# A change to a kernel

A Trainium2 kernel in raw Bass. Each change is traced through the code before it is run; then its result is given, and at the end why.

## The inputs

From the reference program:

~~~python
D_MODEL = 1024
BATCH = 1
SEQ = 1024
DEPTH = 1
CHUNK = 64
Q_BLOCK = 128
HEAD_DIM = 64
A_HEADS = 4
A_VDIM = 2 * HEAD_DIM
B_HEADS = 8
B_LEFT_CHUNKS = 8
B_BAND = (B_LEFT_CHUNKS + 1) * CHUNK
B_REL_CLIP = 128
C_HEADS = 8
T5_BUCKETS = 32
T5_MAX_DIST = 2048
N_BRANCH = 3
A_QK_W = A_HEADS * 2 * HEAD_DIM
A_V_W = A_HEADS * A_VDIM
B_W = B_HEADS * HEAD_DIM
C_W = C_HEADS * HEAD_DIM
IN_WIDTH = 2 * A_QK_W + A_V_W + 3 * B_W + 3 * C_W + C_HEADS + N_BRANCH * D_MODEL
D_FF = -(-8 * D_MODEL // (3 * 256)) * 256
RMS_EPS = 1e-6
NEG_INF = -1e30
kernel_name = "hybrid_gated_diff_band_forget_block"
_drawn_inputs = setup_inputs
def setup_inputs(seed: int = 0) -> dict:
    key = jax.random.key(seed)
    ks = jax.random.split(key, 20)
    f32 = jnp.float32
    nrm = lambda k, shape, s: jax.random.normal(k, shape, f32) * s
    return {
        "x": nrm(ks[0], (BATCH, SEQ, D_MODEL), 1.0),
        "norm_mix_g": 1.0 + nrm(ks[1], (DEPTH, D_MODEL), 0.05),
        "w_in": nrm(ks[2], (DEPTH, D_MODEL, IN_WIDTH), D_MODEL ** -0.5),
        "b_forget": jax.random.uniform(ks[3], (DEPTH, C_HEADS), f32, 2.0, 6.0),
        "diff_lambda": nrm(ks[4], (DEPTH, 4, HEAD_DIM), 0.1),
        "diff_subln_g": 1.0 + nrm(ks[5], (DEPTH, A_VDIM), 0.05),
        "t5_table": nrm(ks[6], (T5_BUCKETS, A_HEADS), 0.5),
        "b_rel_table": nrm(ks[7], (DEPTH, B_REL_CLIP + CHUNK, B_HEADS), 0.5),
        "w_br_a": nrm(ks[8], (DEPTH, A_V_W, D_MODEL), A_V_W ** -0.5),
        "w_br_b": nrm(ks[9], (DEPTH, B_W, D_MODEL), B_W ** -0.5),
        "w_br_c": nrm(ks[10], (DEPTH, C_W, D_MODEL), C_W ** -0.5),
        "w_out": nrm(ks[11], (DEPTH, D_MODEL, D_MODEL), D_MODEL ** -0.5),
        "norm_ffn_g": 1.0 + nrm(ks[12], (DEPTH, D_MODEL), 0.05),
        "w_gate_up": nrm(ks[13], (DEPTH, D_MODEL, 2 * D_FF), D_MODEL ** -0.5),
        "w_down": nrm(ks[14], (DEPTH, D_FF, D_MODEL), D_FF ** -0.5),
        "final_norm_g": 1.0 + nrm(ks[15], (D_MODEL,), 0.05),
    }
def setup_inputs(seed=0):
    import zlib
    import numpy as np
    out = dict(_drawn_inputs(seed))
    spreads = {}
    factors = {'diff_lambda': 50.801}
    for name, (base, spread) in spreads.items():
        noise = np.random.default_rng([zlib.crc32(name.encode()), seed]).standard_normal(out[name].shape)
        drawn = base * np.exp(spread * noise) if base else spread * noise
        out[name] = __import__('jax').numpy.asarray(drawn.astype(out[name].dtype))
    for name, factor in factors.items():
        out[name] = (out[name] * factor).astype(out[name].dtype)
    return out
~~~

## The kernel

This version passes the check below. Parts that the changes do not touch are left out, as marked.

~~~python
import math
from contextlib import ExitStack
import numpy as np
import concourse.bass as bass
from concourse import mybir
F32 = mybir.dt.float32
F32R = mybir.dt.float32r
ALU = mybir.AluOpType
ACT = mybir.ActivationFunctionType
AX = mybir.AxisListType
P = 128
D = 1024
# ... lines 13 to 15 left out
HALF = 512
# ... lines 17 to 34 left out
UPB = UNITS // N_BRANCH
STEPS = 16
# ... lines 37 to 43 left out
def place_of(branch, s):
    if branch == 0:
        return divmod(s, 2)
    return 2 * (s // 4) + s % 2, s % 4 // 2
def tiles_of(branch, i):
    if branch == 1:
        first = max(0, i - BAND_TILES + 1)
        return first, i + 1 - first
    return 0, i + 1
def chunks_of(branch, i):
    n = tiles_of(branch, i)[1]
    return [n] if n <= 4 else [(n + 1) // 2, n // 2]
def turns_of(branch):
    return [s for s in range(STEPS) if branch > 0 or s % 2 == 1]
def chunks_through(branch, s):
    return sum(len(chunks_of(branch, place_of(branch, x)[0])) for x in turns_of(branch) if x <= s)
def halves_of(n):
    return (1, n * P) if n <= 4 else (2, n * P // 2)
UNIT_CHUNKS = [chunks_through(b, STEPS - 1) for b in range(N_BRANCH)]
UNIT_OUTS = 8
assert all(c % 2 == 0 for c in UNIT_CHUNKS)
V_CHUNKS = 2
PIECE_K = 2
# ... lines 67 to 75 stand in the diff
assert PIECES_BEFORE + sum(PIECES_AT) == 6 * GROUP_PIECES
def counts(b, it, du):
    unit = UPB * b + du + 2 * it
    local = du + 2 * it
    chunks = sum(UNIT_CHUNKS[:b]) * UPB + UNIT_CHUNKS[b] * local
    return dict(unit=unit, local=local, step=STEPS * unit, chunks=chunks, outs=UNIT_OUTS * unit,
                banks=chunks + V_CHUNKS * unit)
def build(nc, x, norm_mix_g, w_in, b_forget, diff_lambda, diff_subln_g, t5_table, b_rel_table,
          w_br_a, w_br_b, w_br_c, w_out, norm_ffn_g, w_gate_up, w_down, final_norm_g,
          t5_onehot, rel_onehot, out):
    scratch = dict(
        vec_a=nc.dram_tensor("vec_a_scratch", (A_HEADS, A_VEC), F32, kind="Internal").ap(),
        vec_b=nc.dram_tensor("vec_b_scratch", (B_HEADS, B_VEC), F32, kind="Internal").ap(),
        bias_a=nc.dram_tensor("bias_a_scratch", (P, A_HEADS, A_VEC), F32, kind="Internal").ap(),
        bias_b=nc.dram_tensor("bias_b_scratch", (P, B_HEADS, B_VEC), F32, kind="Internal").ap(),
        neg_c=nc.dram_tensor("neg_c_scratch", (C_HEADS, T), F32, kind="Internal").ap(),
        heads_a=nc.dram_tensor("heads_a_scratch", (T, BR_W), F32, kind="Internal").ap(),
        heads_bc=nc.dram_tensor("heads_bc_scratch", (N_BRANCH - 1, UPB, P, T), F32, kind="Internal").ap(),
    )
    x_tiles = x[0].rearrange("(t p) d -> p t d", p=P)
    w_in_k = w_in[0].rearrange("(k p) n -> p k n", p=P)
    with ExitStack() as whole:
        sb = lambda name, shape, dt=F32: whole.enter_context(nc.sbuf_tensor(name, shape, dt))
# ... lines 99 to 109 left out
        keep["heads_stored"] = whole.enter_context(nc.semaphore("heads_stored"))
        ps = whole.enter_context(nc.psum_tensor("ps", [P, 8 * HALF], F32))
        block_norm(nc, ps, keep, scratch, x_tiles, norm_mix_g, w_in_k, b_forget, diff_lambda,
                   diff_subln_g, t5_table, b_rel_table, norm_ffn_g, t5_onehot, rel_onehot)
        block_attention(nc, ps, keep, scratch, w_in_k, w_br_b)
        with ExitStack() as late:
            merged = late.enter_context(nc.sbuf_tensor("merged", [P, KT * T], F32))
            keep["act_hi"] = late.enter_context(nc.sbuf_tensor("act_hi", [P, BR_K, T], F32R))
            keep["act_lo"] = late.enter_context(nc.sbuf_tensor("act_lo", [P, BR_K, T], F32R))
            block_merge(nc, ps, keep, scratch, merged, w_in_k, (w_br_a, w_br_b, w_br_c), w_out)
            block_ffn(nc, ps, keep, merged, x_tiles, w_out, w_gate_up, w_down, final_norm_g, out)
def bank(ps, n, width=HALF, rows=P):
    return ps[0:rows, n * HALF:n * HALF + width]
# ... lines 123 to 126 left out
def block_norm(nc, ps, keep, scratch, x_tiles, norm_mix_g, w_in_k, b_forget, diff_lambda, diff_subln_g,
               t5_table, b_rel_table, norm_ffn_g, t5_onehot, rel_onehot):
    h_hi, h_lo = keep["h_hi"], keep["h_lo"]
    with ExitStack() as ctx:
        sb = lambda name, shape, dt=F32: ctx.enter_context(nc.sbuf_tensor(name, shape, dt))
        sem = lambda name: ctx.enter_context(nc.semaphore(name))
# ... lines 133 to 198 left out
        def _(act):
# ... lines 200 to 217 left out
            for g in range(2 * KT):
                half, k = divmod(g, KT)
                act.wait_ge(turned, g + 1)
                nc.scalar.activation(h_hi[:, k, half * HALF:(half + 1) * HALF], bank(ps, g % 4), ACT.Copy,
                                     scale=keep["gain_mix"][:, k:k + 1]).then_inc(h_hi_done, 1)
# ... lines 223 to 227 left out
            for half in range(2):
                act.wait_ge(logit, half + 1)
                nc.scalar.activation(z[:, half * HALF:(half + 1) * HALF], bank(ps, 4 + half, rows=C_HEADS), ACT.Identity,
# ... lines 231 to 236 left out
        def _(dve):
# ... lines 238 to 242 left out
            for n, (lo, hi) in enumerate(a_cuts):
                dve.wait_ge(vec_ready, n + 1)
                nc.vector.tensor_copy(t5_vec[:, lo:hi], bank(ps, n, hi - lo, A_HEADS)).then_inc(vec_out, 1)
            for n, (lo, hi) in enumerate(b_cuts):
                dve.wait_ge(vec_ready, len(a_cuts) + n + 1)
                nc.vector.tensor_copy(rel_vec[:, lo:hi], bank(ps, 4 + n, hi - lo, B_HEADS)).then_inc(vec_out, 1)
# ... lines 249 to 251 left out
            for j in range(2):
                nc.vector.tensor_tensor_reduce(
                    out=lam_prod[:, j, :], in0=lam_in[:, 2 * j * HD:(2 * j + 1) * HD],
                    in1=lam_in[:, (2 * j + 1) * HD:(2 * j + 2) * HD], scale=1.0, scalar=0.0,
# ... lines 256 to 268 left out
            for g in range(2 * KT):
# ... lines 270 to 272 left out
                nc.vector.scalar_tensor_tensor(out=h_lo[part], in0=bank(ps, g % 4), scalar=keep["gain_mix"][:, k:k + 1],
# ... lines 274 to 286 left out
            nc.vector.tensor_copy(keep["c_col"][:, :], bank(ps, 6, TT * C_HEADS)).then_inc(c_out, 1)
        @block.tensor
        def _(pe):
            pe.wait_ge(tables_loaded, 96)
            for n, (lo, hi) in enumerate(a_cuts):
                nc.tensor.matmul(bank(ps, n, hi - lo, A_HEADS), t5[:, :], t5_hot[:, lo:hi], start=True, stop=True).then_inc(vec_ready, 1)
            for n, (lo, hi) in enumerate(b_cuts):
                nc.tensor.matmul(bank(ps, 4 + n, hi - lo, B_HEADS), rel[:, 0, :], rel_hot[:, 0, lo:hi], start=True, stop=False)
                nc.tensor.matmul(bank(ps, 4 + n, hi - lo, B_HEADS), rel[0:REL_ROWS - P, 1, :], rel_hot[0:REL_ROWS - P, 1, lo:hi],
# ... lines 296 to 298 left out
            for half in range(2):
                for k in range(KT):
# ... lines 301 to 304 left out
                    for j in range(4):
                        last = nc.tensor.transpose(bank(ps, g % 4)[:, j * P:(j + 1) * P],
# ... lines 307 to 310 left out
                for k in range(KT):
                    pe.wait_ge(h_lo_done, half * KT + k + 1)
                    last = three_passes(nc, bank(ps, 4 + half, rows=C_HEADS), wf_hi[:, k, :], wf_lo[:, k, :],
# ... lines 314 to 316 left out
            for half in range(2):
                cols = slice(half * HALF, (half + 1) * HALF)
                for k in range(KT):
                    three_passes(nc, bank(ps, half), keep["w_hi"][:, 0, k, :], keep["w_lo"][:, 0, k, :],
                                 h_hi[:, k, cols], h_lo[:, k, cols], k == 0, k == KT - 1)
            pe.wait_ge(cum_done, 1)
            for i in range(TT):
                last = nc.tensor.transpose(ps[:, 6 * HALF + i * C_HEADS:6 * HALF + (i + 1) * C_HEADS],
                                           cum[:, i * P:(i + 1) * P], ident[0:C_HEADS, 0:C_HEADS])
            last.then_inc(c_turned, 1)
def newton_rstd(nc, link, rstd, mean, root, inv, tmp):
    link(nc.vector.reciprocal(inv, root))
    link(nc.vector.tensor_tensor(tmp, inv, inv, ALU.mult))
    link(nc.vector.tensor_tensor(tmp, tmp, mean, ALU.mult))
    link(nc.vector.tensor_scalar(tmp, tmp, -0.5, 1.5, ALU.mult, ALU.add))
    link(nc.vector.tensor_tensor(rstd, inv, tmp, ALU.mult))
def block_attention(nc, ps, keep, scratch, w_in_k, w_br_b):
    h_hi, h_lo, ident = keep["h_hi"], keep["h_lo"], keep["ident_r"][:, :].bitcast(F32)
    with ExitStack() as ctx:
        sb = lambda name, shape, dt=F32: ctx.enter_context(nc.sbuf_tensor(name, shape, dt))
        sem = lambda name: ctx.enter_context(nc.semaphore(name))
        q_st = sb("q_stack", [P, 2, 2, T], F32R)
        k_st = sb("k_stack", [P, 2, 4, T], F32R)
        v_st = sb("v_split", [P, 2, TT, 2 * P], F32R)
        v_fm = keep["gate_first"]
        bias = keep["bias"]
        w_raw, w_hi, w_lo = keep["w_raw"], keep["w_hi"], keep["w_lo"]
        with ExitStack() as first:
            sa = lambda name, shape, dt=F32: first.enter_context(nc.sbuf_tensor(name, shape, dt))
            probs_a = sa("probs_a", [P, 4, T])
            pta_hi, pta_lo = sa("probs_ta_hi", [P, 4, HALF], F32R), sa("probs_ta_lo", [P, 4, HALF], F32R)
        probs_bc = sb("probs_bc", [P, 3, T])
        ptb_hi, ptb_lo = sb("probs_tb_hi", [P, 2, TT, 2 * P], F32R), sb("probs_tb_lo", [P, 2, TT, 2 * P], F32R)
        heads = sb("heads_out", [P, T])
# ... lines 351 to 357 stand in the diff
        proj_ready, proj_hi, proj_out = sem("proj_ready"), sem("proj_hi"), sem("proj_out")
        k_shifted = sem("k_shifted")
        bias_loaded = [sem("bias_loaded0"), sem("bias_loaded1")]
        bias_cut, bias_masked = sem("bias_cut"), sem("bias_masked")
        scores_ready, scores_read, shift_ready = sem("scores_ready"), sem("scores_read"), sem("shift_ready")
        scores_seen = sem("scores_seen")
        probs_ready, rinv_ready, ratio_ready, mixed = sem("probs_ready"), sem("rinv_ready"), sem("ratio_ready"), sem("maps_mixed")
        scaled = sem("probs_scaled")
        turned, turned_hi, turned_out = sem("chunk_turned"), sem("chunk_hi"), sem("chunk_out")
        pv_chunk, pv_group, o_low_ready, o_out = sem("pv_chunk"), sem("pv_group"), sem("o_low_ready"), sem("o_out")
        heads_loaded = sem("first_heads_loaded")
        mask_made, causal_done = sem("mask_made"), sem("causal_done")
        heads_stored = keep["heads_stored"]
        scores = [ps[:, m * 2 * HALF:(m + 1) * 2 * HALF] for m in range(2)]
        def scores_view(s, n):
            pieces, width = halves_of(n)
            return scores[s % 2].rearrange("p (h c) -> p h c", h=2)[:, 0:pieces, 0:width]
        def row_view(row, n):
            return row.rearrange("p (h c) -> p h c", h=halves_of(n)[0])
        def probs_of(b, s):
            return probs_a[:, s % 4, :] if b == 0 else probs_bc[:, s % 3, :]
        turn_bank = [bank(ps, 4), bank(ps, 5)]
        pv_bank = bank(ps, 7)
# ... lines 381 to 387 stand in the diff
            i = 2 * (g // 2)
            first = tiles_of(b, i)[0]
            return first, i + 2 - first
        def turned_place(pt, b, i, m, tile, size):
            at = tiles_of(b, i)[0] + tile - keys_of(b, 2 * (i // 2))[0]
            return pt[:, m, at:at + size, (i % 2) * P:(i % 2 + 1) * P]
        PART = [1, 0, 2]
        LAST_SLAB = 3 * UNITS - 1
        block = ctx.enter_context(nc.Block())
        @block.sync
        def _(sp):
            def load_slab(w):
                unit, j = divmod(w, 3)
                b, u = divmod(unit, UPB)
                col = b * BR_COLS + PART[j] * BR_W + u * P
                sp.wait_ge(w_split, w - 1)
                sp.dma_start(w_raw[:, w % 2, :, :], w_in_k[:, :, col:col + P]).then_inc(w_loaded[w % 2], 16)
            def load_bias(unit):
                b, u = divmod(unit, UPB)
                dst = bias[:, unit % 2, :, :]
                if b == 0:
                    src = bass.AP(scratch["bias_a"].tensor, u * A_VEC + P - 1, [[A_HEADS * A_VEC - 1, P], [0, 2], [1, A_SPAN]])
                elif b == 1:
# ... lines 411 to 416 left out
            def shift_k(unit):
                sp.wait_ge(proj_out, 6 * unit + 2)
# ... lines 419 to 421 left out
            def store_heads(unit):
                b, u = divmod(unit, UPB)
                if b == 0:
                    sp.wait_ge(o_out, UNIT_OUTS * (unit + 1))
                    sp.dma_start(scratch["heads_a"].rearrange("(t p) f -> p t f", p=P)[:, :, u * P:(u + 1) * P],
                                 heads.rearrange("p (t f) -> p t f", f=P)).then_inc(heads_stored, 16)
                else:
                    sp.wait_ge(o_out, UNIT_OUTS * (unit + 1))
# ... lines 430 to 437 left out
            for unit in range(UNITS):
# ... lines 439 to 448 left out
                elif unit + 2 == UNITS:
# ... lines 450 to 495 left out
        def _(act):
# ... lines 497 to 499 left out
            def project_out(unit, g, par):
                cols, src = slice((g % 2) * HALF, (g % 2 + 1) * HALF), proj_bank(unit, g)
                act.wait_ge(proj_ready, 6 * unit + (g + 1))
                if isinstance(unit, int) and unit == UNITS:
                    nc.scalar.activation(keep["gate_first"][:, cols], src, ACT.Copy).then_inc(proj_out, 1)
                elif g >= 4:
                    nc.scalar.activation(v_fm[:, cols], src, ACT.Copy).then_inc(proj_out, 1)
                elif g < 2:
                    nc.scalar.activation(k_st[0:HD, par, 0, cols], src[0:HD, :], ACT.Copy).then_inc(proj_hi, 1)
                    nc.scalar.activation(k_st[HD:P, par, 2, cols], src[HD:P, :], ACT.Copy).then_inc(proj_hi, 1)
                else:
                    nc.scalar.activation(q_st[0:HD, par, 0, cols], src[0:HD, :], ACT.Copy, scale=HD ** -0.5).then_inc(proj_hi, 1)
                    nc.scalar.activation(q_st[HD:P, par, 1, cols], src[HD:P, :], ACT.Copy, scale=HD ** -0.5).then_inc(proj_hi, 1)
# ... lines 513 to 521 left out
            def exp(b, c, s):
                n = tiles_of(b, place_of(b, s)[0])[1] * P
                if b == 2:
                    act.wait_ge(shift_ready, STEPS * (c["unit"] - 2 * UPB) + (s + 1))
                else:
                    act.wait_ge(scores_read, c["step"] + (s + 1))
                row = probs_of(b, s)[:, 0:n]
                nc.scalar.activation(row, row, ACT.Exp, scale=-1.0,
                                     bias=(shift if b == 2 else neg_max)[:, s % 4:s % 4 + 1],
                                     accum_out=rowsum[:, s % 4:s % 4 + 1]).then_inc(probs_ready, 1)
            def chunks_hi(b, c, s):
                done, tile = chunks_through(b, s - 1), 0
                i, m = place_of(b, s)
                for j, size in enumerate(chunks_of(b, i)):
                    lc = done + j
                    act.wait_ge(turned, c["banks"] + (V_CHUNKS + lc + 1))
                    if b == 0:
                        if lc >= 4:
                            act.wait_ge(pv_chunk, c["chunks"] + (lc - 3))
                        nc.scalar.activation(pta_hi[:, lc % 4, 0:size * P], turn_bank[lc % 2][:, 0:size * P], ACT.Copy).then_inc(turned_hi, 1)
                    else:
                        nc.scalar.activation(turned_place(ptb_hi, b, i, m, tile, size),
                                             turn_bank[lc % 2][:, 0:size * P].rearrange("p (t q) -> p t q", q=P),
                                             ACT.Copy).then_inc(turned_hi, 1)
                    tile += size
            def o_low_a(c, i):
# ... lines 548 to 554 stand in the diff
                act.wait_ge(pv_group, GROUPS * (c["unit"] - UPB) + (g + 1))
                nc.scalar.activation(o_low[near, :], pv_half(g)[far, :], ACT.Copy).then_inc(o_low_ready, 1)
            def unit_body(b, it, du, last=False):
                c = counts(b, it, du)
                slab = 3 * (c["unit"] + 1)
                turns = turns_of(b)
                exp(b, c, 0)
                exp(b, c, 1)
# ... lines 563 to 572 stand in the diff
                        project_out(c["unit"] + 1, EVAC_AT[s], 1 - du)
                    if s in turns:
                        chunks_hi(b, c, s)
                    if s + 2 < STEPS:
                        exp(b, c, s + 2)
                    if last and s == 3:
                        act.wait_ge(w_loaded[1], 8 * LAST_SLAB + 24)
                        nc.scalar.activation(w_hi[:, 1, 0:BR_K, :], w_raw[:, 1, 0:BR_K, :], ACT.Copy).then_inc(w_hi_done, 1)
                    if not last and s in SPLIT_AT:
                        j = SPLIT_AT[s]
# ... lines 583 to 588 stand in the diff
            split_hi(2, 0, 1)
            project_out(0, 2, 0)
            project_out(0, 3, 0)
            split_hi(3, 1, 1)
            act.wait_ge(proj_out, 4)
            project_out(0, 4, 0)
            project_out(0, 5, 0)
            for b in range(2):
                with act.Fori(0, UPB // 2) as it:
                    unit_body(b, it, 0)
                    unit_body(b, it, 1)
            unit_body(2, 0, 0)
            unit_body(2, 0, 1)
            unit_body(2, 1, 0)
            unit_body(2, 1, 1, last=True)
        @block.vector
        def _(dve):
            def project_low(unit, g, par):
                cols, src = slice((g % 2) * HALF, (g % 2 + 1) * HALF), proj_bank(unit, g)
                if g >= 4:
                    return
                dve.wait_ge(proj_hi, 8 * unit + (2 * g + 1))
                if g < 2:
                    nc.vector.tensor_tensor(k_st[0:HD, par, 1, cols], src[0:HD, :],
                                            k_st[0:HD, par, 0, cols].bitcast(F32), ALU.subtract)
                    dve.wait_ge(proj_hi, 8 * unit + (2 * g + 2))
                    nc.vector.tensor_tensor(k_st[HD:P, par, 3, cols], src[HD:P, :],
                                            k_st[HD:P, par, 2, cols].bitcast(F32), ALU.subtract).then_inc(proj_out, 1)
                else:
                    nc.vector.scalar_tensor_tensor(out=q_st[HD:P, par, 0, cols], in0=src[0:HD, :], scalar=HD ** -0.5,
                                                   in1=q_st[0:HD, par, 0, cols].bitcast(F32), op0=ALU.mult, op1=ALU.subtract)
                    dve.wait_ge(proj_hi, 8 * unit + (2 * g + 2))
                    nc.vector.scalar_tensor_tensor(out=q_st[0:HD, par, 1, cols], in0=src[HD:P, :], scalar=HD ** -0.5,
                                                   in1=q_st[HD:P, par, 1, cols].bitcast(F32), op0=ALU.mult,
                                                   op1=ALU.subtract).then_inc(proj_out, 1)
# ... lines 624 to 633 left out
            def read_scores(b, c, s):
                i, m = place_of(b, s)
                n = tiles_of(b, i)[1]
                col = slice(s % 4, s % 4 + 1)
                dve.wait_ge(scores_ready, c["step"] + (s + 1))
                if b == 0 and s >= 4:
                    dve.wait_ge(turned, c["banks"] + (V_CHUNKS + chunks_through(b, s - 3)))
                if b > 0 and s >= 3:
                    dve.wait_ge(turned, c["banks"] + (V_CHUNKS + chunks_through(b, s - 3)))
                if b < 2:
                    dve.sem_inc(scores_seen, 1)
                window = bias[:, c["par"], m, 0:n * P] if b == 2 else bias[:, c["par"], m, T - n * P:T]
                nc.vector.tensor_tensor_reduce(out=row_view(probs_of(b, s)[:, 0:n * P], n), in0=scores_view(s, n),
                                               in1=row_view(window, n), scale=-1.0,
                                               scalar=3.0e38, op0=ALU.add, op1=ALU.min,
                                               accum_out=neg_max[:, col]).then_inc(scores_read, 1)
                if b == 2:
                    h = 2 * c["local"] + m
                    c_q = keep["c_col"][:, i * C_HEADS + h:i * C_HEADS + h + 1]
                    dve.wait_ge(scores_read, c["step"] + (s + 1))
                    nc.vector.tensor_scalar(shift[:, col], neg_max[:, col], c_q, c_q, ALU.subtract, ALU.add).then_inc(shift_ready, 1)
            def chunks_low(b, c, s):
                done, tile = chunks_through(b, s - 1), 0
                i, m = place_of(b, s)
                for j, size in enumerate(chunks_of(b, i)):
                    lc = done + j
                    dve.wait_ge(turned_hi, c["banks"] + (V_CHUNKS + lc + 1))
                    if b == 0:
                        nc.vector.tensor_tensor(pta_lo[:, lc % 4, 0:size * P], turn_bank[lc % 2][:, 0:size * P],
                                                pta_hi[:, lc % 4, 0:size * P].bitcast(F32), ALU.subtract).then_inc(turned_out, 1)
                    else:
                        nc.vector.tensor_tensor(turned_place(ptb_lo, b, i, m, tile, size),
                                                turn_bank[lc % 2][:, 0:size * P].rearrange("p (t q) -> p t q", q=P),
                                                turned_place(ptb_hi, b, i, m, tile, size).bitcast(F32),
                                                ALU.subtract).then_inc(turned_out, 1)
                    tile += size
            def scale_probs(b, c, s):
                turns = STEPS * (c["unit"] - UPB) + (s + 1)
                row = probs_of(b, s)[:, 0:tiles_of(b, place_of(b, s)[0])[1] * P]
                dve.wait_ge(probs_ready, c["step"] + (s + 1))
                nc.vector.reciprocal(rinv[:, s % 4:s % 4 + 1], rowsum[:, s % 4:s % 4 + 1]).then_inc(rinv_ready, 1)
                dve.wait_ge(rinv_ready, UPB * UNIT_OUTS + turns)
                nc.vector.tensor_scalar(row, row, rinv[:, s % 4:s % 4 + 1], None, ALU.mult).then_inc(scaled, 1)
            def mix_maps(c, i):
# ... lines 678 to 686 stand in the diff
                                               in1=probs_a[:, q, 0:n], op0=ALU.mult, op1=ALU.add).then_inc(mixed, 1)
            def heads_room(c):
                dve.wait_ge(heads_stored, 16 * (c["unit"] + 1))
            def o_out_a(c, i):
                if i == 0:
# ... lines 692 to 698 stand in the diff
                if g == 0:
                    heads_room(c)
                dve.wait_ge(o_low_ready, c["outs"] + (g + 1))
                nc.vector.tensor_tensor(heads[near, g // 2 * 2 * P:(g // 2 + 1) * 2 * P], pv_half(g)[near, :],
                                        o_low[near, :], ALU.add).then_inc(o_out, 1)
            def unit_body(b, it, du, project=True):
                c = counts(b, it, du) | {"par": du}
                turns = turns_of(b)
                if b < 2:
                    dve.wait_ge(bias_masked, c["unit"] + 1)
                    if b == 1:
                        dve.wait_ge(bias_cut, c["local"] + 1)
                else:
                    dve.wait_ge(bias_loaded[du], 16 * (c["unit"] // 2 + 1))
                read_scores(b, c, 0)
                read_scores(b, c, 1)
                for lc in range(V_CHUNKS):
                    v_low(b, c, lc, du)
# ... lines 717 to 736 stand in the diff
            nc.vector.tensor_copy(causal_r[:, :], mask_tile).then_inc(causal_done, 1)
            for b in range(2):
                with dve.Fori(0, UPB // 2) as it:
                    unit_body(b, it, 0)
                    unit_body(b, it, 1)
            unit_body(2, 0, 0)
            unit_body(2, 0, 1)
            unit_body(2, 1, 0)
            unit_body(2, 1, 1, project=False)
        @block.tensor
        def _(pe):
            def piece(unit, n, slot):
                g, part = divmod(n, GROUP_PIECES)
                j = g // 2
                cols = slice((g % 2) * HALF, (g % 2 + 1) * HALF)
# ... lines 752 to 758 stand in the diff
                if part == GROUP_PIECES - 1:
                    last.then_inc(proj_ready, 1)
            def score(b, c, s, last):
                i, m = place_of(b, s)
                par = c["par"]
                first, n = tiles_of(b, i)
                pieces, width = halves_of(n)
                if s == 0:
                    pe.wait_ge(proj_out, 6 * c["unit"] + 4)
                    pe.wait_ge(k_shifted, 32 * c["unit"] + 32)
# ... lines 769 to 775 stand in the diff
                    diagonal = b == 2 and piece == pieces - 1
                    dst = scores[s % 2][:, piece * HALF:piece * HALF + width]
                    nc.tensor.matmul(dst, q, k_st[:, par, 2 * m, keys], start=True, stop=False)
                    last_one = nc.tensor.matmul(dst, q, k_st[:, par, 2 * m + 1, keys], start=False, stop=not diagonal)
                    if diagonal:
                        last_one = nc.tensor.matmul(dst[:, width - P:width], keep["ident_r"][:, :], causal_r[:, :],
                                                    start=False, stop=True)
                last_one.then_inc(scores_ready, 1)
            def turn_v(c):
                pe.wait_ge(proj_out, 6 * c["unit"] + 6)
                for lc in range(V_CHUNKS):
                    for j in range(4):
                        last = nc.tensor.transpose(turn_bank[lc % 2][:, j * P:(j + 1) * P],
                                                   v_fm[:, (4 * lc + j) * P:(4 * lc + j + 1) * P], ident[:, :])
                    last.then_inc(turned, 1)
            def turn_probs(b, c, s):
                done = chunks_through(b, s - 1)
                i = place_of(b, s)[0]
                if b == 0:
                    pe.wait_ge(mixed, c["outs"] + (i + 1))
                    src = probs_a[:, 2 * (i % 2), :]
                else:
                    pe.wait_ge(scaled, STEPS * (c["unit"] - UPB) + (s + 1))
# ... lines 799 to 802 left out
                    pe.wait_ge(turned_out, c["banks"] + (V_CHUNKS + lc - 1))
                    for x in range(size):
                        last = nc.tensor.transpose(turn_bank[lc % 2][:, x * P:(x + 1) * P],
                                                   src[:, tile * P:(tile + 1) * P], ident[:, :])
                        tile += 1
                    last.then_inc(turned, 1)
            def times_v_a(c, i):
                done = chunks_through(0, 2 * i)
                n = i + 1
                tile = 0
                if i >= 1:
                    pe.wait_ge(o_out, c["outs"] + i)
                for j, size in enumerate(chunks_of(0, i)):
                    lc = done + j
                    pe.wait_ge(turned_out, c["banks"] + (V_CHUNKS + lc + 1))
                    for x in range(size):
                        v = v_st[:, c["par"], tile, :]
                        nc.tensor.matmul(pv_bank[:, 0:2 * P], pta_hi[:, lc % 4, x * P:(x + 1) * P], v,
                                         start=tile == 0, stop=False)
                        last = nc.tensor.matmul(pv_bank[:, 0:2 * P], pta_lo[:, lc % 4, x * P:(x + 1) * P], v,
                                                start=False, stop=tile == n - 1)
                        tile += 1
                    last.then_inc(pv_chunk, 1)
            def times_v_bc(b, c, g):
                i, m = 2 * (g // 2), g % 2
                first, n = keys_of(b, g)
                if g >= 2:
                    pe.wait_ge(o_out, c["outs"] + (g - 1))
                elif b == 1 and g == 0:
                    pe.wait_ge(o_out, c["outs"])
                pe.wait_ge(turned_out, c["banks"] + (V_CHUNKS + chunks_through(b, 2 * g + 1)))
                both = [k for k in range(n) if first + k <= i and first + k >= tiles_of(b, i + 1)[0]]
                one = [k for k in range(n) if k not in both]
                for k in both + one:
                    lo = 0 if first + k <= i else P
                    hi = 2 * P if first + k >= tiles_of(b, i + 1)[0] else P
                    v = v_st[:, c["par"], first + k, m * P:(m + 1) * P]
                    nc.tensor.matmul(pv_half(g)[:, lo:hi], v, ptb_hi[:, m, k, lo:hi], start=k == both[0], stop=False)
                    last = nc.tensor.matmul(pv_half(g)[:, lo:hi], v, ptb_lo[:, m, k, lo:hi], start=False, stop=k == (both + one)[-1])
                last.then_inc(pv_group, 1)
            def unit_body(b, it, du, last=False):
                c = counts(b, it, du) | {"par": du}
                turns = turns_of(b)
                pieces_at = LAST_PIECES_AT if last else PIECES_AT
                done = [0]
                def next_pieces(n):
                    for _ in range(n):
                        slab = done[0] // (2 * GROUP_PIECES)
                        piece(c["unit"] + 1, done[0], (1 + du + slab) % 2)
                        done[0] += 1
                score(b, c, 0, last)
                score(b, c, 1, last)
                if not last:
                    next_pieces(PIECES_BEFORE_V)
                turn_v(c)
                if not last:
                    next_pieces(PIECES_BEFORE - PIECES_BEFORE_V)
                for s in range(STEPS + 1):
                    if s + 2 < STEPS:
                        score(b, c, s + 2, last)
                    if s in turns:
# ... lines 864 to 882 left out
def block_merge(nc, ps, keep, scratch, merged, w_in_k, w_br, w_out):
    h_hi, h_lo, ident = keep["h_hi"], keep["h_lo"], keep["ident_r"][:, :].bitcast(F32)
    with ExitStack() as ctx:
        sb = lambda name, shape, dt=F32: ctx.enter_context(nc.sbuf_tensor(name, shape, dt))
        sem = lambda name: ctx.enter_context(nc.semaphore(name))
# ... lines 888 to 921 left out
        def turn_view(t):
            return bank(ps, 4 + t % 4 if isinstance(t, int) else 4).rearrange("p (k f) -> p k f", k=BR_K)
# ... lines 924 to 963 left out
        def _(act):
# ... lines 965 to 976 left out
            def o_high(b, t):
# ... lines 978 to 981 left out
                nc.scalar.activation(o_hi[b % 2][:, :, bass.ds(t * P, P)], turn_view(t), ACT.Copy,
                                     scale=keep["gain_sub"][:, :]).then_inc(o_hi_done, 1)
            def tile_body(b, nt, q):
# ... lines 985 to 994 left out
                for half in range(2):
# ... lines 996 to 998 left out
                    src = keep["gate_first"][:, half * HALF:(half + 1) * HALF] if isinstance(q, int) and q == 0 else bank(ps, half)
# ... lines 1000 to 1020 left out
        def _(dve):
# ... lines 1022 to 1029 left out
            def o_low(b, t):
# ... lines 1031 to 1062 left out
            def tile_body(b, nt, q):
                if isinstance(q, int) and q == 0:
                    gate_low(1)
                    for t in range(TURNS):
                        o_low(0, t)
                if b and isinstance(nt, int) and nt == 0:
                    o_low(b, TURNS - 1)
# ... lines 1070 to 1072 left out
                if b < N_BRANCH - 1 and not (isinstance(nt, int) and nt == 0):
                    o_low(b + 1, nt - 1)
                if isinstance(q, int) and q == LAST:
                    split_first()
                elif not (isinstance(q, int) and q == 0):
                    gate_low(q + 1)
                for half in range(2):
# ... lines 1080 to 1082 left out
                    nc.vector.tensor_tensor(prod[:, half, :] if b else dst, bank(ps, 2 + half), sig[:, half, :],
# ... lines 1084 to 1104 left out
        def _(pe):
# ... lines 1106 to 1111 left out
            def gate(q, halves=(0, 1)):
                pe.wait_ge(g_split, q + 1)
                for half in halves:
                    cols = slice(half * HALF, (half + 1) * HALF)
                    for k in range(KT):
                        last = three_passes(nc, bank(ps, half), g_hi[:, k, :], g_lo[:, k, :],
                                            h_hi[:, k, cols], h_lo[:, k, cols], k == 0, k == KT - 1)
                    last.then_inc(gate_ready, 1)
            def tile_body(b, nt, q):
# ... lines 1121 to 1125 left out
                elif isinstance(q, int) and q == 1:
# ... lines 1127 to 1134 left out
                for half in range(2):
                    cols = slice(half * HALF, (half + 1) * HALF)
                    for k in range(BR_K):
                        last = three_passes(nc, bank(ps, 2 + half), b_hi[:, k, :], b_lo[:, k, :],
# ... lines 1139 to 1142 left out
def block_ffn(nc, ps, keep, merged, x_tiles, w_out, w_gate_up, w_down, final_norm_g, out):
# ... lines 1144 to 1148 left out
    with ExitStack() as ctx:
        sb = lambda name, shape, dt=F32: ctx.enter_context(nc.sbuf_tensor(name, shape, dt))
        sem = lambda name: ctx.enter_context(nc.semaphore(name))
# ... lines 1152 to 1183 left out
        def turn_bank(g):
            return bank(ps, 4 * (g // KT) + g % 4)
# ... lines 1186 to 1237 left out
        def slot_free(eng, kind, i):
            if kind in (D0, D1):
                eng.wait_ge(down_ready, OUTS * i + OUTS * OUT_GROUPS)
            elif kind in (D0_LAST, D1_LAST):
                eng.wait_ge(gate_ready if kind == D0_LAST else up_ready, 4 * PAIRS)
            elif kind in (G0, U0):
# ... lines 1244 to 1248 left out
        def _(act):
# ... lines 1250 to 1254 left out
            def silu_part(i, j):
                for half in range(2):
# ... lines 1257 to 1260 left out
                    nc.scalar.activation(silu[:, half, :], bank(ps, half), ACT.Silu).then_inc(silu_done, 1)
# ... lines 1262 to 1289 left out
            def h_high(half):
                for k in range(KT):
                    g = half * KT + k
                    act.wait_ge(turned, g + 1)
                    nc.scalar.activation(h_hi[:, k, half * HALF:(half + 1) * HALF], turn_bank(g), ACT.Copy,
                                         scale=keep["gain_ffn"][:, k:k + 1]).then_inc(h2_hi, 1)
# ... lines 1296 to 1329 left out
        def _(dve):
# ... lines 1331 to 1340 left out
            def add_group(group, outputs=range(OUTS)):
                for o in outputs:
# ... lines 1343 to 1345 left out
                    nc.vector.tensor_tensor(res[:, t, cols], res[:, t, cols], bank(ps, 4 + o % 4), ALU.add).then_inc(added, 1)
            def hid_part(i, par, j):
                for half in range(2):
# ... lines 1349 to 1353 left out
                    nc.vector.tensor_tensor(hid[:, half, :], bank(ps, 2 + half), silu[:, half, :], ALU.mult).then_inc(hid_done, 1)
# ... lines 1355 to 1374 left out
            def scale(half, tiles):
# ... lines 1376 to 1407 left out
            scale(0, range(0, 2))
            add_group(group, [11])
            scale(0, range(2, 4))
# ... lines 1411 to 1416 left out
            scale(1, range(4))
# ... lines 1418 to 1455 left out
        def _(pe):
            def down(group, a, w, outputs=range(OUTS)):
                for o in outputs:
# ... lines 1459 to 1462 left out
                    for kk in range(2):
                        last = three_passes(nc, bank(ps, 4 + o % 4), a[kk][0][:, rows], a[kk][1][:, rows],
# ... lines 1465 to 1469 left out
            def up(slab, base_bank, ready, halves=(0, 1)):
# ... lines 1471 to 1474 left out
                for half in halves:
# ... lines 1476 to 1478 left out
                    for k in range(KT):
                        last = three_passes(nc, bank(ps, base_bank + half), wh[:, k, :], wl[:, k, :],
# ... lines 1481 to 1558 left out
~~~

## The check

Each version is built for the chip and then run in the instruction-level simulator with its race detector on. The run must end, and the outputs must be finite and agree with the reference within bounds. A version can fail by a data race, a semaphore race, a deadlock, NaN or inf, wrong values, a read of memory that it has not written, or a refusal by the build. The simulator fills memory that was never written with NaN and refuses most reads of bytes that still belong to an earlier tile.

## Change 1, to the kernel above

~~~diff
--- before.py
+++ after.py
@@ -67,9 +67,10 @@
 GROUP_PIECES = KT // PIECE_K
 PIECES_BEFORE = 4
 PIECES_BEFORE_V = 2
-PIECES_AT = [2, 2, 2, 2, 0, 2, 2, 0, 2, 2, 0, 1, 1, 1, 1, 0, 0]
-EVAC_AT = {0: 0, 2: 1, 4: 2, 7: 3, 10: 4, 16: 5}
-SPLIT_AT = {0: 1, 5: 2, 10: 3}
+PIECES_AT = [2, 2, 2, 2, 1, 1, 1, 1, 0, 1, 1, 1, 1, 1, 1, 2, 0]
+EVAC_AT = {0: 0, 2: 1, 4: 2, 8: 3, 13: 4, 16: 5}
+SPLIT_AT = {0: 1, 4: 2, 8: 3}
+PROJ_BANKS = (3, 6, 1, 6, 6, 6)
 LAST_PIECES_AT = [0, 1, 0, 1, 0, 1, 0, 1, 0, 1, 0, 1, 0, 1, 1, 0, 0]
 LAST_EVAC_AT = {8: 0, 16: 1}
 assert sum(LAST_PIECES_AT) == 2 * GROUP_PIECES
@@ -351,7 +352,8 @@
         o_low = sb("o_low", [P, 2 * P])
         causal_r = sb("causal_r", [P, P], F32R)
         mask_tile = heads[:, 0:P]
-        neg_max, shift, rowsum, rinv = (sb(n, [P, 4]) for n in ("neg_max", "shift", "rowsum", "rinv"))
+        neg_max, shift, rowsum = (sb(n, [P, 4]) for n in ("neg_max", "shift", "rowsum"))
+        rinv = sb("rinv", [P, 8])
         ratio = sb("ratio", [P, 2])
         w_loaded = [sem("w_loaded0"), sem("w_loaded1")]
         w_hi_done, w_split = sem("w_hi_done"), sem("w_split")
@@ -381,7 +383,7 @@
         def proj_bank(unit, g):
             if isinstance(unit, int) and unit in (0, UNITS):
                 return bank(ps, (0, 1, 2, 3, 5, 6)[g] if unit == 0 else 6)
-            return bank(ps, (3, 1, 6, 6, 6, 6)[g])
+            return bank(ps, PROJ_BANKS[g])
         def pv_half(g):
             return pv_bank[:, (g % 2) * 2 * P:(g % 2 + 1) * 2 * P]
         def keys_of(b, g):
@@ -548,7 +550,7 @@
                 act.wait_ge(pv_chunk, c["chunks"] + chunks_through(0, 2 * i + 1))
                 act.wait_ge(rinv_ready, c["outs"] + (i + 1))
                 nc.scalar.activation(o_low[:, i % 2 * P:(i % 2 + 1) * P], pv_bank[:, P:2 * P], ACT.Copy,
-                                     scale=rinv[:, 2 * (i % 2):2 * (i % 2) + 1]).then_inc(o_low_ready, 1)
+                                     scale=rinv[:, 2 * (i % 4):2 * (i % 4) + 1]).then_inc(o_low_ready, 1)
             def o_low_bc(c, g):
                 m = g % 2
                 near, far = slice(m * HD, (m + 1) * HD), slice((1 - m) * HD, (2 - m) * HD)
@@ -563,10 +565,6 @@
                 for lc in range(V_CHUNKS):
                     v_hi(b, c, lc, du)
                 for s in range(STEPS + 2):
-                    if b == 0 and s >= 3 and s % 2 == 1:
-                        o_low_a(c, (s - 3) // 2)
-                    if b > 0 and s >= 3 and s % 2 == 1:
-                        o_low_bc(c, (s - 3) // 2)
                     if last and s in LAST_EVAC_AT:
                         project_out(UNITS, LAST_EVAC_AT[s], 0)
                     elif not last and s in EVAC_AT:
@@ -583,6 +581,10 @@
                         odd = 3 * (du + 1) + j
                         act.wait_ge(proj_ready, 2 * (slab + (j - 1)))
                         split_hi(slab + j, odd % 2, 6 * b + 3 * it + odd // 2)
+                    if b == 0 and s >= 3 and s % 2 == 1:
+                        o_low_a(c, (s - 3) // 2)
+                    if b > 0 and s >= 3 and s % 2 == 1:
+                        o_low_bc(c, (s - 3) // 2)
             act.sem_inc(w_hi_done, 2)
             project_out(0, 0, 0)
             project_out(0, 1, 0)
@@ -678,9 +680,10 @@
                 q = 2 * (i % 2)
                 n = (i + 1) * P
                 dve.wait_ge(probs_ready, c["step"] + (2 * i + 2))
-                nc.vector.reciprocal(rinv[:, q:q + 2], rowsum[:, q:q + 2]).then_inc(rinv_ready, 1)
+                r = 2 * (i % 4)
+                nc.vector.reciprocal(rinv[:, r:r + 2], rowsum[:, q:q + 2]).then_inc(rinv_ready, 1)
                 dve.wait_ge(rinv_ready, c["outs"] + (i + 1))
-                nc.vector.tensor_scalar(ratio[:, i % 2:i % 2 + 1], rowsum[:, q:q + 1], rinv[:, q + 1:q + 2],
+                nc.vector.tensor_scalar(ratio[:, i % 2:i % 2 + 1], rowsum[:, q:q + 1], rinv[:, r + 1:r + 2],
                                         keep["neg_lam"][:, :], ALU.mult, ALU.mult).then_inc(ratio_ready, 1)
                 dve.wait_ge(ratio_ready, c["outs"] + (i + 1))
                 nc.vector.scalar_tensor_tensor(out=probs_a[:, q, 0:n], in0=probs_a[:, q + 1, 0:n], scalar=ratio[:, i % 2:i % 2 + 1],
@@ -692,7 +695,7 @@
                     heads_room(c)
                 dve.wait_ge(o_low_ready, c["outs"] + (i + 1))
                 nc.vector.scalar_tensor_tensor(out=heads[:, i * P:(i + 1) * P], in0=pv_bank[:, 0:P],
-                                               scalar=rinv[:, 2 * (i % 2):2 * (i % 2) + 1], in1=o_low[:, i % 2 * P:(i % 2 + 1) * P],
+                                               scalar=rinv[:, 2 * (i % 4):2 * (i % 4) + 1], in1=o_low[:, i % 2 * P:(i % 2 + 1) * P],
                                                op0=ALU.mult, op1=ALU.add).then_inc(o_out, 1)
             def o_out_bc(c, g):
                 near = slice((g % 2) * HD, (g % 2 + 1) * HD)
@@ -717,20 +720,20 @@
                 if b > 0:
                     scale_probs(b, c, 0)
                 for s in range(STEPS + 2):
+                    if b == 0 and s % 2 == 0 and s < STEPS:
+                        mix_maps(c, s // 2)
+                    if project and s in EVAC_AT:
+                        project_low(c["unit"] + 1, EVAC_AT[s], 1 - du)
+                    if b > 0 and s + 1 < STEPS:
+                        scale_probs(b, c, s + 1)
+                    if s + 2 < STEPS:
+                        read_scores(b, c, s + 2)
+                    if s in turns:
+                        chunks_low(b, c, s)
                     if b == 0 and s >= 3 and s % 2 == 1:
                         o_out_a(c, (s - 3) // 2)
                     if b > 0 and s >= 3 and s % 2 == 1:
                         o_out_bc(c, (s - 3) // 2)
-                    if b == 0 and s % 2 == 0 and s < STEPS:
-                        mix_maps(c, s // 2)
-                    if project and s in EVAC_AT:
-                        project_low(c["unit"] + 1, EVAC_AT[s], 1 - du)
-                    if s + 2 < STEPS:
-                        read_scores(b, c, s + 2)
-                    if b > 0 and s + 1 < STEPS:
-                        scale_probs(b, c, s + 1)
-                    if s in turns:
-                        chunks_low(b, c, s)
             for g in range(4):
                 project_low(0, g, 0)
             dve.wait_ge(mask_made, 2)
@@ -752,7 +755,8 @@
                 if part == 0 and g % 2 == 0:
                     pe.wait_ge(w_split, 3 * unit + (j + 1))
                 if part == 0 and not (isinstance(unit, int) and unit == 0):
-                    pe.wait_ge(proj_out, 6 * unit + g)
+                    same = [x for x in range(g) if PROJ_BANKS[x] == PROJ_BANKS[g]]
+                    pe.wait_ge(proj_out, 6 * unit + (same[-1] + 1 if same else 0))
                 for k in range(PIECE_K * part, PIECE_K * (part + 1)):
                     last = three_passes(nc, proj_bank(unit, g), w_hi[:, slot, k, :], w_lo[:, slot, k, :],
                                         h_hi[:, k, cols], h_lo[:, k, cols], k == 0, k == KT - 1)
@@ -769,7 +773,7 @@
                 if s >= 2:
                     pe.wait_ge(scores_read, c["step"] + (s - 1))
                 if s == STEPS // 2 and not last:
-                    pe.wait_ge(proj_out, 6 * c["unit"] + 8)
+                    pe.wait_ge(proj_out, 6 * c["unit"] + 9)
                 q = q_st[:, par, m, i * P:(i + 1) * P]
                 for piece in range(pieces):
                     keys = slice(first * P + piece * width, first * P + (piece + 1) * width)
~~~

### Trace

1. The diff, hunk by hunk.
- Schedules: `PIECES_AT`, `EVAC_AT` (3, 4 now at s=8, 13) and `SPLIT_AT` (s=0, 4, 8) change. New `PROJ_BANKS = (3, 6, 1, 6, 6, 6)`.
- `rinv` grows from [P,4] to [P,8].
- `proj_bank`: group 1 goes to bank 6, group 2 to bank 1.
- `o_low_a`, `o_out_a` and `mix_maps` index `rinv` by `2*(i%4)`.
- ACT: `o_low_*` move to the end of a step.
- DVE: `o_out_*` move to the end, and `scale_probs(s+1)` now precedes `read_scores(s+2)`.
- PE `piece`: the `proj_out` wait follows the last group on the same bank.
- PE `score` at s=8 waits for `proj_out` +9.

2. Piece counts. The new `PIECES_AT` sums to 8+4+0+6+2+0 = 20, and 4+20 = 24 = 6·4, so the assert holds. Pieces done after each step: 4 before the loop, s0 6, s1 8, s2 10, s3 12, s4 13, s5 14, s6 15, s7 16, s8 16, s9 17, s12 20, s13 21, s14 22, s15 24. So g1 runs at s0-1, g2 at s2-3, g3 at s4-7, g4 at s9-12 and g5 at s13-15. Evacuations come at s=0, 2, 4, 8, 13, 16, each after its group's last piece. The position of `next_pieces` in the PE step (lines 864-882) is left out; the visible part puts `score(s+2)` first.

3. New `proj_out` waits, with U the unit being projected. g0, g1 and g2 wait for 6U, g3 for 6U+2, g4 for 6U+4 and g5 for 6U+5.
- Bank 6 sequence: g5 of U-1, then g1, g3, g4, g5. g1 is covered by 6U, which `turn_v` also awaits as `6*c["unit"]+6`.
- Incrementers are DVE for g0-3 and ACT for g4-5. Can different increments meet one value? The ACT increment for g4 follows `proj_ready` of g4, whose pieces waited for 6U+4. DVE g0 of U follows ACT's g0 copy, which comes after ACT's g5 of U-1 in program order. The count stays in group order.

4. Bank 1 is the second half of `scores[0]`, written only when n>4.
- b=0, 2: even s with n>4 starts at s=8 (b=0: i=s//2=4; b=1, 2: i=2*(s//4)+s%2=4).
- `score(8)` waits for 6c+9 = 6U+3, the DVE read of g2. It issues at PE step 6, while `project_low` g2 sits at DVE step 4 and needs ACT step 4 and PE step 3. No cycle arises.
- The previous unit's reads of bank 1 end at `read_scores(14)`. g2 follows `score(2)`, which awaited `scores_read` ≥ step+1, and that covers them.
- Bank 3 keeps g0, with the first odd write at s=9, after the same wait.

5. Weight slots. `SPLIT_AT` j=2 at ACT step 4 awaits `proj_ready` ≥ 2(3U+1) = 6U+2, which is g1 done at PE step 1, so slab 3U's slot is free. j=3 at ACT step 8 awaits 6U+4, g3 done at PE step 7. The consumers are g2 at PE step 2 (`w_split` 3U+2, split at step 0), g4 at step 9 (3U+3, split at step 4) and the next g0 (split at step 8). The low split lives in left-out lines. Every visible wait points backwards.

6. `rinv` for b=0. `mix_maps(i)` is at DVE step 2i and `o_out_a(i)` at step 2i+3.
- `mix_maps(i)` writes columns 2(i%4) and 2(i%4)+1 before any read, since the readers wait on `rinv_ready` and `o_low_ready`.
- Reuse is by `mix_maps(i+4)` at step 2i+8. Before it, DVE has passed `o_low_ready` for i+2. It has also passed `chunks_low` waits behind PE work that followed `o_out` ≥ i+1 in `times_v_a(i+1)`.
- `scale_probs` keeps columns 0-3. The reuse is ordered.

7. `rowsum`, b>0. `exp(s+4)` overwrites the column that the reciprocal of `scale_probs(s)` reads. `exp(s+4)` awaits `read_scores(s+4)` at DVE step s+2, and `scale_probs(s)` at step s-1 has waited on `rinv_ready` by then. Ordered. Deadlock? `scale_probs(s+1)` needs `exp(s+1)`, at ACT step s-1, which needs `read_scores(s+1)` from DVE step s-1. The chain runs backwards.

8. `o_low` and the PV bank for b=0. `o_low_a(i)` awaits `pv_chunk` of `times_v_a(i)`, which awaited `o_out` ≥ outs+i. All earlier DVE reads of `o_low` and `pv_bank` are therefore complete, wherever the calls stand in the step. `o_out_a(i)` is now after `chunks_low(2i+3)`, which needs `turn_probs(2i+3)`. `times_v_a(i+1)` needs those chunks anyway, so it follows that turn on PE.

9. The PV bank for b>0. `pv_half(g)` alternates between the two halves of bank 7, and for g >= 2 `times_v_bc(g)` waits only `o_out` ≥ outs+g-1, i.e. `o_out(g-2)`. It also waits for `turned_out` through `chunks_through(b, 2g+1)`, i.e. `chunks_low(2g+1)`. Was that second wait what kept PE off bank 7 during the reads of group g-1?
- Before the change, DVE step 2g+1 = 2(g-1)+3 ran `o_out_bc(g-1)` first, with its `o_low_ready` wait, and `chunks_low(2g+1)` last. The ACT read `o_low_bc(g-1)` was complete, and the DVE read came earlier on the same queue, before the `turned_out` increment that PE awaited.
- After the change, `chunks_low(2g+1)` precedes `o_out_bc(g-1)`, and on ACT `chunks_hi(2g+1)` precedes `o_low_bc(g-1)`.

10. Run with b=1, g=1.
- The `o_out` wait does not apply: `g >= 2` is false and `g == 0` is false. The only wait is `turned_out` through step 3.
- DVE step 3 raises that count in `chunks_low(3)`, then reaches `o_out_bc(0)`, which reads `pv_half(0)[near, :]`: columns 0-255, partitions 0-63.
- ACT step 3 runs `chunks_hi(3)`, `exp(5)` and then `o_low_bc(0)`, which reads `pv_half(0)[far, :]`, partitions 64-127.
- PE is released at that moment and writes `pv_half(1)`, columns 256-511, on all 128 partitions, since `v` has 128 columns.
- For g=2..7 the same holds: the wait covers g-2, not g-1.
- Nothing printed orders these accesses. A PE wait cannot depend on `o_out(g-1)` through later turns either, unless `times_v_bc(g)` came after `turn_probs(2g+3)`; the call site is left out.
- The Trainium skill, page "PSUM — Partial Sum Buffer", states that two engines on one bank × quadrant collide even on disjoint columns, and that guarding goes by bank, not address. This is an unordered TensorE write against ScalarE and VectorE reads in bank 7.

11. `o_low` for b>0. `o_low_bc(g)` writes `o_low[near]`, last read by `o_out_bc(g-2)`. It awaits `pv_group(g)`, whose matmuls awaited `o_out(g-2)`. Ordered. `ptb` overwrite: `chunks_hi(2g+4)` follows `o_low_bc(g)` at step 2g+3, which awaited `pv_group`, so the slot is free.

12. Weighing. The counts, bank reassignments, `rinv` widening and slot waits close, and no cycle was found. The remaining fault is step 10: from the first b=1 unit, `times_v_bc(g)` writes bank 7 with no order against the reads of the other half, an order that the old DVE position supplied. The bytes are disjoint, so the outcome depends on a check by bank, which the check counts among its races. The forecast is a data race in the form of a PSUM bank conflict.

Verdict before the run: it fails with a data race (chance of passing: 35 in 100).

### Result

The version failed with a data race.

~~~text
PsumBankConflict: PSUM bank conflict (core 0): PE WRITE(ps) and the earlier Activation READ(ps) both use PSUM bank 7, partitions 64-95, and nothing orders them: the earlier instruction is Activation instruction #274 and engine PE is only synchronized with Activation instructions through #272.
Prior Instruction I-1483 : ACT Activation wait:S[pv_group]>=R[Activation_tmp_1480] out=[dt.float32@o_low_set:[[256, 64], [1, 256]]] in=[dt.float32@ps_set+265728:[[4096, 64], [1, 256]], 0, 1, 0] func=ActivationFunctionType.Copy  update:S[o_low_ready]++1
Current Instruction I-5933 :  PE Matmult wait:S[chunk_out]>=R[PE_tmp_5930] out=[dt.float32@ps_set+3840:[[4096, 128], [1, 256]]] in=[dt.float32r@probs_tb_hi_set+2048:[[4096, 128], [1, 256]], dt.float32r@v_split_set+128:[[4096, 128], [1, 128]]] start_tensor_calc=True stop_tensor_calc=False tile_size=(128, 128) tile_position=(0, 0) 
~~~

## Trying a fix

Step 10: `times_v_bc` writes bank 7 unordered against Activation #274, an `o_low_bc` read; PE knows Activation through #272. PE must await `o_out(g-1)`. Step 3 missed a sibling: for `UNITS`, both groups use bank 6, yet group 1 waits only `6 * unit`.

~~~diff
--- before.py
+++ after.py
@@ -756,5 +756,6 @@
                     pe.wait_ge(w_split, 3 * unit + (j + 1))
                 if part == 0 and not (isinstance(unit, int) and unit == 0):
-                    same = [x for x in range(g) if PROJ_BANKS[x] == PROJ_BANKS[g]]
+                    banks = (6,) * 6 if isinstance(unit, int) and unit == UNITS else PROJ_BANKS
+                    same = [x for x in range(g) if banks[x] == banks[g]]
                     pe.wait_ge(proj_out, 6 * unit + (same[-1] + 1 if same else 0))
                 for k in range(PIECE_K * part, PIECE_K * (part + 1)):
@@ -831,6 +832,6 @@
                 i, m = 2 * (g // 2), g % 2
                 first, n = keys_of(b, g)
-                if g >= 2:
-                    pe.wait_ge(o_out, c["outs"] + (g - 1))
+                if g >= 1:
+                    pe.wait_ge(o_out, c["outs"] + g)
                 elif b == 1 and g == 0:
                     pe.wait_ge(o_out, c["outs"])
~~~

`o_out` of g-1 follows `o_low_ready`, so one wait covers both readers of bank 7. If `times_v_bc(g)` sits at PE step 2g+2, as is likely, the wait points back to DVE and ACT step 2g+1 and closes no cycle. Group 1 of `UNITS` now waits for the copy at ACT step 8, whose pieces end at PE step 7. The risk left is in unprinted call sites, weight splits and loads. Chance of passing: 77 in 100.

The patched version passed the check.

The run confirms that waiting for `o_out` of g-1 cures the bank 7 race without a deadlock; the patched version was not run on a chip. The call site that the try assumed, PE step 2g+2, is not printed; the run shows only that the wait closes no cycle where the call really stands. PE gives up writing one half while the other is read. The `UNITS` hunk was never tested alone and is likely redundant: the `turned_out` wait of `turn_probs` at s=9 already follows ACT's copy at step 8, if the left-out call places the pieces after it.

## Why change 1 failed

Before the change, `o_out_bc(g-1)` with its `o_low_ready` wait preceded `chunks_low(2g+1)` on DVE, so PE's `turned_out` wait also covered the ACT read.

The deciding rule is the check's, and the Trainium skill, page "PSUM — Partial Sum Buffer", agrees: two engines on one bank × quadrant collide even on disjoint columns. On a chip, an overlap would raise `PSUM_COLLISION` and give wrong reads (not run).

The trace in hindsight. Steps 9 and 10 decided it, and they hold. Step 8 is too wide: `times_v_a` waits on `o_out` only under `if i >= 1`. For i=0 the order comes from its `turned_out` wait, because `chunks_low(1)` follows the previous unit's `o_out_a(7)` on DVE. Step 11 is too wide in the same way for g < 2, where the printed `o_out` wait is only the one for b=1, g=0; both conclusions still hold.

Step 3 lists one bank sequence for every unit, but `proj_bank` puts both groups of `UNITS` in bank 6, while the new wait goes by `PROJ_BANKS`. Its list of incrementers leaves out `UNITS` as well: there ACT raises `proj_out` for both groups. The mismatch in the wait is real, yet no run showed it to be a race. `chunks_hi` at s=8 follows `project_out` on ACT, and the first turn of s=9 waits for a chunk of s=8.

The result settles two doubts: the left-out call site of `times_v_bc` gives no order, and the check goes by bank on disjoint bytes. The unordered DVE read in `o_out_bc(g-1)`, also named, is not in the message; the patched version's wait covers it. Steps 2, 5 and 10 rested partly on left-out PE and low-split lines. Step 9's old DVE order rested on queue order.

To carry over. When the readers of a PSUM bank are moved later on their queues, check whether a PE wait on another semaphore had been ordering them by position alone. Where two column halves of one bank alternate on the same 32-partition quadrants, the PE write must be ordered, by its own wait or through another, after the other engines' reads of the other half, not only of its own.
